# A change to a kernel

A Trainium2 kernel in raw Bass. Each change is traced through the code before it is run; then its result is given, and at the end why.

## The inputs

From the reference program:

~~~python
D_MODEL = 1024
BATCH = 1
SEQ = 256
DEPTH = 1
CHUNK = 64
D_POOL = D_MODEL // 2
POOL_WINDOWS = (2, 4, 8, 16)
POOL_GROUPS = len(POOL_WINDOWS)
POOL_GROUP_DIM = D_POOL // POOL_GROUPS
D_CONV = D_MODEL // 2
CONV_WIDTH = 3
D_IN = D_POOL + 3 * D_CONV + 2 * D_MODEL
N_KEYS = 128
N_EXPERTS = N_KEYS * N_KEYS
PEER_HEADS = 8
PEER_QUERY_DIM = 256
PEER_HALF = PEER_QUERY_DIM // 2
PEER_TOPK = 16
PEER_TOKEN_BLOCK = 128
RMS_EPS = 1e-6
HEAD_DIM = 64
MIX_WIDTH = D_MODEL
RWKV_WIDTH = MIX_WIDTH // 2
MOBA_WIDTH = MIX_WIDTH - RWKV_WIDTH
RWKV_HEADS = RWKV_WIDTH // HEAD_DIM
MOBA_HEADS = MOBA_WIDTH // HEAD_DIM
DECAY_LORA = max(32, int(round(1.8 * D_MODEL ** 0.5 / 32)) * 32)
AAA_LORA = max(32, int(round(1.8 * D_MODEL ** 0.5 / 32)) * 32)
GATE_LORA = max(32, int(round(0.6 * D_MODEL ** 0.8 / 32)) * 32)
RWKV_LN_EPS = 64e-5
RWKV_PROJ = 3 * RWKV_WIDTH + DECAY_LORA + AAA_LORA + GATE_LORA
MOBA_PROJ = 3 * MOBA_WIDTH
IN_COLS = RWKV_PROJ + MOBA_PROJ
TOP_K = 4
def setup_inputs(seed=0):
    out = dict(first_inputs(seed))
    for name, value in second_inputs(seed + 1).items():
        if name != "x":
            out[name + "_2"] = value
    return out
def setup_inputs(seed=0):
    import zlib
    import numpy as np
    out = dict(_drawn_inputs(seed))
    spreads = {}
    factors = {'pool_scale': 2.718,
     'norm1_g_2': 3.817,
     'rwkv_w_up_2': 8.0,
     'rwkv_k_k_2': 36.216,
     'rwkv_k_a_2': 3.604,
     'rwkv_ln_g_2': 38.848,
     'rwkv_ln_b_2': 64.0,
     'q_norm_g_2': 6.982,
     'k_norm_g_2': 7.706,
     'b_router_2': 45.304,
     'b_gate_up_2': 64.0,
     'b_down_2': 190.288,
     'norm2_g_2': 8.0}
    for name, (base, spread) in spreads.items():
        noise = np.random.default_rng([zlib.crc32(name.encode()), seed]).standard_normal(out[name].shape)
        drawn = base * np.exp(spread * noise) if base else spread * noise
        out[name] = __import__('jax').numpy.asarray(drawn.astype(out[name].dtype))
    for name, factor in factors.items():
        out[name] = (out[name] * factor).astype(out[name].dtype)
    return out
~~~

## The kernel

This version passes the check below. Parts that the changes do not touch are left out, as marked.

~~~python
from contextlib import ExitStack
import numpy as np
import concourse.bass as bass
from concourse import mybir
F32 = mybir.dt.float32
U32 = mybir.dt.uint32
I32 = mybir.dt.int32
ALU = mybir.AluOpType
ACT = mybir.ActivationFunctionType
AX_X = mybir.AxisListType.X
P = 128
D = 1024
# ... lines 13 to 45 left out
MBANK = ((4, 5), (6, 7))
V_BANK = (4, 5)
# ... lines 48 to 74 left out
    for tt in range(TT):
# ... lines 76 to 184 left out
def build(nc, xd, stream, colsd, matsd, rowsd, badad, expert_uv, w_gate_up, w_down, bias_moe, out):
    with ExitStack() as ctx:
# ... lines 187 to 197 left out
        ident = sb("ident", [P, P])
        ones = sb("ones", [P, P])
# ... lines 200 to 204 left out
        before = sb("before", [P, P])
# ... lines 206 to 214 left out
        psum = ctx.enter_context(nc.psum_tensor("psum", [P, 8, 512], F32))
# ... lines 216 to 247 left out
        S = area(4096, TT, HP, NK)
# ... lines 249 to 344 left out
        shifted_col = peer_g[:, 0, 4 * NC:4 * NC + 15].unsqueeze(2)
# ... lines 346 to 353 left out
        vec_step = sem("vec_step")
# ... lines 355 to 386 left out
        v_done = sem("v_done")
# ... lines 388 to 507 left out
        def _(sp):
# ... lines 509 to 561 left out
        def _(pool):
# ... lines 563 to 573 left out
            make(pool.memset(ident[:], 0.0))
            make(pool.memset(ones[:], 1.0))
            make(pool.affine_select(out=ident[:], in_=ident[:], compare_op=ALU.not_equal, fill=1.0, base=0,
# ... lines 577 to 588 left out
            make(keep(hb, ones[:].rearrange("p (b c) -> p b c", b=2), [[-HD, 2], [0, HD]], ALU.is_ge, by_row=1))
            make(keep(hb, hb, [[HD, 2], [0, HD]], ALU.is_ge, base=HD - 1, by_row=-1))
            make(keep(before[:], ones[:], [[1, P]], ALU.is_gt, by_row=-1))
            in_chunks = [[-CL, P // CL], [0, CL]]
            for m, op in ((0, ALU.is_gt), (1, ALU.is_ge)):
                mm = full_st[:, m, :]
                make(keep(mm, ones[:], [[1, P]], op, by_row=-1))
# ... lines 596 to 598 left out
            make(keep(mm, ones[:], [[-1, P]], ALU.is_gt, by_row=1))
# ... lines 600 to 617 left out
        def _(act):
# ... lines 619 to 623 left out
            act.dma_start(brow_r[:], rowsd[:, 2 * D:2 * D + NE].to_broadcast([P, NE])).then_inc(loaded_p, 16)
# ... lines 625 to 662 left out
            for n in range(N_Z):
# ... lines 664 to 671 left out
                if n == 6:
                    act.wait_ge(p_ready, 1)
                    act.dma_start(gffn, rowsd[:, 0:D].to_broadcast([P, D])).then_inc(loaded_rows, 16)
# ... lines 675 to 721 left out
            def attention(tt):
# ... lines 723 to 725 left out
                for q, dst in enumerate((mq[tt], mk[:, :, a:b], mv[:, tt, :].rearrange("p (a t) -> p a t", a=4))):
                    yield "mb%d.1" % (2 * q + 1)
                    act.wait_ge(chunk_done, AT["mb", MB_ORDER[2 * q + 1], tt] + 1)
                    bank = MBANK[tt][q] if q < 2 else V_BANK[tt]
                    act.copy(dst, psum[:, bank, :].rearrange("p (a t) -> p a t", a=4)).then_inc(mb_out, 1)
# ... lines 731 to 835 left out
            act.dma_start(gfin, rowsd[:, D:2 * D].to_broadcast([P, D])).then_inc(loaded_rows, 16)
# ... lines 837 to 874 left out
        def _(dve):
# ... lines 876 to 1011 left out
            over_chunks(ident_c[:], ident[:])
            dve.tensor_tensor(ident2[:], ident[:, 0:HD], ident[:, HD:P], ALU.add).then_inc(gate_made, 1)
# ... lines 1014 to 1022 left out
            def selection(g):
# ... lines 1024 to 1047 left out
                def numbers(ranks):
# ... lines 1049 to 1060 left out
                    def at_place(half):
                        sh = [P, nk, TOPK]
                        return dve.tensor_tensor(eqn, pos_f[:, half, 0:nk].unsqueeze(2).to_broadcast(sh),
                                                 iota16[:].unsqueeze(1).to_broadcast(sh), ALU.is_equal)
                    def key_there(half):
                        sh = [P, nh, per, TOPK]
                        return dve.tensor_tensor(e4, e4, top_f[:, 0:nh, half, :].unsqueeze(2).to_broadcast(sh), ALU.mult)
# ... lines 1068 to 1079 left out
                ordered(dve.tensor_tensor(c4, top_s[:, 0:nh, 0, :].unsqueeze(3).to_broadcast(shape),
                                          top_s[:, 0:nh, 1, :].unsqueeze(2).to_broadcast(shape), ALU.add))
# ... lines 1082 to 1092 left out
                dve.tensor_tensor(g3, fin_s[:, 0:nh, :], fin_s[:, 0:nh, 0:1].to_broadcast([P, nh, TOPK]),
# ... lines 1094 to 1100 left out
                dve.tensor_tensor(g3, g3, gsm[:, 2 + tt, hs].unsqueeze(2).to_broadcast([P, nh, TOPK]),
# ... lines 1102 to 1112 left out
            def bank4(bank):
                return psum[:, bank, :].rearrange("p (a t) -> p a t", a=4)
# ... lines 1115 to 1151 left out
            def mixer(tt):
# ... lines 1153 to 1309 left out
                for i in range(2):
# ... lines 1311 to 1313 left out
                    mask = mask_st[:].rearrange("p a t -> p (a t)").unsqueeze(1).unsqueeze(1)
                    dve.tensor_tensor(gr[tt][:, i, :, :].rearrange("p (c b) x -> p b c x", b=2), src,
                                      mask.to_broadcast([P, 2, 4, 2 * CL]), ALU.mult).then_inc(gram_out, 1)
# ... lines 1317 to 1319 left out
                dve.tensor_tensor(si[tt][:, :, 1, :], gr[tt][:, 0, :, 0:CL], ident_c[:].unsqueeze(1).to_broadcast(sh),
                                  ALU.add).then_inc(nt_out, 1)
                dve.wait_ge(nt_mm, tt + 1)
                dve.tensor_tensor(nts[tt].rearrange("p (c b) t -> p b c t", b=2),
                                  psum[:, 2:4, 0:P].rearrange("p b (c t) -> p b c t", c=4),
                                  mask_ts[:].unsqueeze(1).unsqueeze(1).to_broadcast([P, 2, 4, CL]),
# ... lines 1326 to 1343 left out
                for j, b0 in enumerate(FG_BANK[0::2]):
# ... lines 1345 to 1347 left out
                    dve.tensor_tensor(phi[tt][:, 2 * j:2 * j + 2, :, :], f,
                                      ident2[:].unsqueeze(1).unsqueeze(1).to_broadcast([P, 2, 4, HD]),
# ... lines 1350 to 1354 left out
                for c in range(P // CL):
                    yield "st%d" % c
                    g = tt * (P // CL) + c
                    if g < NC - 1:
                        dve.wait_ge(st_mm, g + 1)
                        dve.tensor_tensor(states[g + 1], psum[:, FG_BANK[c], T:2 * T].rearrange("p (a i) -> p a i", a=4),
                                          pl[:, :, g:g + 1].to_broadcast([P, 4, HD]), ALU.mult).then_inc(st_out, 1)
# ... lines 1362 to 1405 left out
            for _ in range(FIRST_HALF):
                next(own)
            gated(1, range(4, KD))
            for _ in own:
# ... lines 1410 to 1412 left out
            for c in range(PICKS):
# ... lines 1414 to 1416 left out
                for _ in range(PIECES_BY[c] - (PIECES_BY[c - 1] if c else 0)):
# ... lines 1418 to 1430 left out
            def router_weights():
# ... lines 1432 to 1434 left out
                dve.tensor_tensor(eqe, lg, top8[:, :, 0:1].to_broadcast(sh), ALU.subtract).then_inc(wexp_in, 1)
# ... lines 1436 to 1439 left out
                ordered(dve.tensor_tensor(wts, wts, wsum[:, 1, :].unsqueeze(2).to_broadcast(sh), ALU.mult))
# ... lines 1441 to 1445 left out
            def front_out(f):
# ... lines 1447 to 1450 left out
                sc_ = evcols[:, 1, :].rearrange("p (h j) -> p j h", h=2).unsqueeze(3).to_broadcast(sh4)
                sf_ = modcols[:, 2, :].rearrange("p (h j) -> p j h", h=2).unsqueeze(3).to_broadcast(sh4)
# ... lines 1453 to 1496 left out
        def _(pe):
            def turn(n, src):
                pe.wait_ge(xn_ready[n], TT)
                for k in range(KD):
                    if k >= 4:
                        pe.wait_ge(hT_ready[n], k - 3)
                    for tt in range(TT):
                        last = pe.transpose(psum[:, 4 + k % 4, tt * P:(tt + 1) * P], src[:, tt, k * P:(k + 1) * P], ident[:])
                    last.then_inc(turned[n], 1)
            def turn_tile(n, src, tt, banks):
                pe.wait_ge(xn_ready[n], tt + 1)
                for k in range(KD):
                    last = pe.transpose(psum[:, banks[k // 4], (k % 4) * P:(k % 4 + 1) * P], src[:, k * P:(k + 1) * P],
                                        ident[:])
# ... lines 1511 to 1514 left out
            def channels(n, acts, bank):
                chunk(n)
                for c in range(2):
                    for k in range(KD):
                        if n == 0 and c == 0:
                            pe.wait_ge(hT_ready[0], k + 1)
                        last = pe.matmul(psum[:, bank, c * T:(c + 1) * T], wide(n)[:, k, c * P:(c + 1) * P],
# ... lines 1522 to 1526 left out
            def ada(i):
# ... lines 1528 to 1530 left out
                for g in range(4):
                    pe.matmul(psum[32 * g:32 * g + 32, 6 + i % 2, 0:CW], ones[:, 0:32], ada_sum[:, i % 2, g, :],
                              start=True, stop=True).then_inc(chunk_done, 1)
            def modulation(i):
# ... lines 1535 to 1537 left out
                if ADA_PARTS[i] in (2, 5):
                    for g in range(4):
                        last = pe.matmul(psum[:, g // 2, (g % 2) * CW:(g % 2 + 1) * CW],
                                         ident[:, 32 * g:32 * g + 1].to_broadcast([P, P]), mrow[:, i % 2, :],
                                         start=True, stop=True)
                else:
                    for j in range(2):
                        last = pe.transpose(psum[:, 0, j * P:(j + 1) * P], mrow[:, i % 2, j * P:(j + 1) * P], ident[:])
# ... lines 1546 to 1601 left out
            def query_block(u, i):
# ... lines 1603 to 1610 left out
                bank, o = (2 + u % 2, i * P) if u else (i // 2, i % 2 * P)
                for k in range(KD):
                    last = pe.matmul(psum[:, bank, o:o + P], wide(n)[:, k, cs], h2T[:, k, ts],
# ... lines 1614 to 1649 left out
                        last = pe.matmul(psum[o:o + 64, 6 * tt + h, :], diag[rows, c % 4, :],
                                         rows_of[b][rows, 1, h * 512:(h + 1) * 512],
                                         start=(k == 0), stop=(k == HK - 1), skip_group_check=True)
                last.then_inc(v_done, 1)
            branches(0, range(KD))
            modulation(N_PARTS - 1)
            pe.wait_ge(mod_out, 2 * N_PARTS)
            mixed_out(0)
            branches(1, range(4))
            turn_tile(1, h2[0], 0, (6, 7))
            for i in range(3):
                query_block(0, i)
            first_scores(0)
            query_block(0, 3)
            first_scores(1)
            branches(1, range(4, KD))
            mixed_out(1)
            def attention(tt):
                nkt = tt + 1
                B0, B1 = MBANK[tt]
                for p, i in enumerate(MB_ORDER):
                    n = AT["mb", i, tt]
                    half = psum[:, MBANK[tt][p // 2] if p < 4 else V_BANK[tt], (p % 2) * CW:(p % 2 + 1) * CW]
                    yield "mb%d.0" % p
                    if p == 0:
                        pe.wait_ge(hT_ready[2], KD + 4 * tt)
                        if tt:
                            pe.wait_ge(hT_more, 4)
                    chunk(n)
                    if p == 4:
                        pe.wait_ge(mb_out, 3 * tt + 1)
                    for c in range(2):
                        if c:
                            yield "mb%d.1" % p
                        if i >= 4:
                            for k in range(4 * c, 4 * c + 4):
                                last = pe.matmul(half, hT3[tt][:, k, :], wide(n)[:, k, :], start=(k == 0), stop=(k == KD - 1),
                                                 skip_group_check=True)
                        else:
                            for k in range(KD):
                                last = pe.matmul(half[:, c * P:(c + 1) * P], wide(n)[:, k, c * P:(c + 1) * P],
                                                 hT3[tt][:, k, :], start=(k == 0), stop=(k == KD - 1), skip_group_check=True)
                    last.then_inc(chunk_done, 1)
                yield "msum"
                pe.wait_ge(msq_ready, tt + 1)
                pe.wait_ge(mb_out, 3 * tt + 2 if tt else 3)
                for i in range(2):
                    last = pe.matmul(psum[:, MBANK[tt][i], :], headblk[:], msq[tt][:, i, :], start=True, stop=True)
                last.then_inc(msum_mm, 1)
                heads = 4 // nkt
                for j in range(nkt):
                    yield "mscore%d" % j
                    pe.wait_ge(mqk_ready, 2 * (tt + 1))
                    if j:
                        pe.wait_ge(sc_read, tt + j)
                    for i in range(heads):
                        c = heads * j + i
                        for par in range(2):
                            rows = slice(HD * par, HD * par + HD)
                            last = pe.matmul(psum[:, MBANK[tt][par], i * nkt * P:(i + 1) * nkt * P], mq[tt][rows, c, :],
                                             mk[rows, c, 0:nkt * P], start=True, stop=True)
                    last.then_inc(sc_mm, 1)
                for par in range(2):
                    yield "mturn%d" % par
                    pe.wait_ge(prob_ready, 2 * tt + par + 1)
                    if par and tt:
                        pe.wait_ge(prT_ready, 2 * tt + 1)
                    for c in range(4):
                        for kt in range(nkt):
                            at = (c * nkt + kt) * P
                            last = pe.transpose(psum[:, MBANK[tt][0 if tt else par] + at // 512, at % 512:at % 512 + P],
                                                sc[tt][:, 4 * par + c, kt * P:(kt + 1) * P], ident[:])
                    last.then_inc(pr_mm, 1)
                yield "att"
                pe.wait_ge(prT_ready, 2 * tt + 2)
                for c in range(4):
                    for kt in range(nkt):
                        for par in range(2):
                            h = 2 * c + par
                            last = pe.matmul(psum[HD * par:HD * par + HD, B0, c * P:(c + 1) * P],
# ... lines 1730 to 1737 stand in the diff
                    for k in range(KD):
                        last = pe.matmul(psum[:, 3, 0:NE], modcols[:, 2, k:k + 1].to_broadcast([P, P]),
                                         mats[:, M_ROUTER + k * NE:M_ROUTER + (k + 1) * NE],
                                         start=(k == 0), stop=(k == KD - 1))
                    last.then_inc(router_mm, 1)
                for p, i in enumerate(RW_ORDER):
                    n = AT["rw", i, tt]
                    half = psum[:, 2 + p // 2 % 2, (p % 2) * CW:(p % 2 + 1) * CW]
                    for c in range(2):
                        yield "rw%d.%d" % (p, c)
                        if c == 0:
                            if p == 0:
                                pe.wait_ge(hT_ready[2], KD + 4 * tt)
                                if tt:
                                    pe.wait_ge(hT_more, 4)
                            if p == 2 and tt == 0:
                                pe.wait_ge(wr_out, 1)
                            chunk(n)
                            if p >= 4 and p % 2 == 0:
                                pe.wait_ge(rw_out, 4 * tt + p // 2 - 1)
                        if i < N_RW - 1:
                            for k in range(KD):
                                last = pe.matmul(half[:, c * P:(c + 1) * P], wide(n)[:, k, c * P:(c + 1) * P],
                                                 hT3[tt][:, k, :], start=(k == 0), stop=(k == KD - 1), skip_group_check=True)
                        else:
                            w = slot(n)[:, 0:KD * LAST].rearrange("p (k c) -> p k c", k=KD)
                            for k in range(4 * c, 4 * c + 4):
                                last = pe.matmul(half[0:LAST, 0:P], w[:, k, :], hT3[tt][:, k, :], start=(k == 0),
                                                 stop=(k == KD - 1), skip_group_check=True)
                    last.then_inc(chunk_done, 1)
                    if p == 3:
                        yield "lora"
                        pe.wait_ge(lora_in, 3 * tt + 1)
                        for c in range(4):
                            for i, rows in ((0, slice(0, 64)), (1, slice(64, 128))):
                                last = pe.matmul(psum[:, i, c * P:(c + 1) * P], mats[rows, M_LORA + c * P:M_LORA + (c + 1) * P],
                                                 ps[tt][rows, 12, :], start=True, stop=True)
                                if c == 3:
                                    last.then_inc(lora_mm, 1)
                    if p == 5:
                        yield "ksum"
                        pe.wait_ge(ksq_ready, tt + 1)
                        pe.wait_ge(sig_out, 9 * tt + 4)
                        pe.matmul(psum[:, 0, :], headblk[:], t1[tt].rearrange("p a t -> p (a t)"), start=True,
                                  stop=True).then_inc(ksum_mm, 1)
                yield "bonus"
                pe.wait_ge(rkk_ready, 4 * (tt + 1))
                pe.wait_ge(sig_out, 9 * tt + 8)
                pe.matmul(psum[:, 1, :], headblk[:], t2[tt].rearrange("p a t -> p (a t)"), start=True,
                          stop=True).then_inc(bon_mm, 1)
                yield "gup"
                pe.wait_ge(lora_in, 3 * tt + 3)
                pe.wait_ge(rw_out, 4 * (tt + 1))
                for c in range(4):
                    o = psum[:, 2, c * P:(c + 1) * P]
                    pe.matmul(o, mats[:, M_GUP + c * P:M_GUP + (c + 1) * P], ps[tt][:, 13, :], start=True, stop=False)
                    last = pe.matmul(o, mats[0:LAST, M_GUP + W2 + c * P:M_GUP + W2 + (c + 1) * P], ps[tt][0:LAST, 14, :],
                                     start=False, stop=True)
                last.then_inc(lora_mm, 1)
                yield "tok"
                pe.wait_ge(tilde, tt + 1)
                pe.wait_ge(sig_out, 9 * tt + 9)
                for i, src in enumerate((ar[tt][:, :, 0, :], bt[tt], kt_[tt], ps[tt][:, 8:12, :])):
                    for c in range(4):
                        last = pe.transpose(psum[:, i, c * P:(c + 1) * P], src[:, c, :], ident[:])
                    last.then_inc(tok_mm, 1)
                def chunk_rows(ch):
                    return slice(CL * ch, CL * ch + CL)
                for i, src in enumerate((bt[tt], kt_[tt])):
                    yield "gram%d" % i
                    if i == 0 and tt == 0:
                        pe.wait_ge(ym_ready, 1)
                    if i == 0 and tt:
                        pe.wait_ge(mb_out, 3 * TT)
                    if i:
                        pe.wait_ge(tok_ready, 4 * tt + 4)
                    for c in range(4):
                        for ch in range(P // CL):
                            ts = chunk_rows(ch)
                            for par in range(2):
# ... lines 1818 to 1831 left out
                def within(bank, lhs, rhs, w):
                    for h in range(NH):
                        b, at = bank + h * w // W2, h * w % W2
# ... lines 1835 to 1854 left out
                        pe.wait_ge(ix_out, 4 * tt + lv - 2)
                    within(0, t_src, (begun, both, both, inverse, inverse)[lv - 1],
                           2 * CL if lv in (2, 3) else CL).then_inc(ps_mm, 1)
                def heads_of(t):
                    return t.rearrange("p (h c) -> p h c", h=NH)
                v_tok = heads_of(tok[tt][:, 3, :])
                yield "z1"
                pe.wait_ge(ix_out, 4 * tt + 4)
                within(0, gr[tt][:, 1, :, 0:CL], lambda ts, h: v_tok[ts, h, :], HD).then_inc(wu_mm, 1)
                yield "wu"
                pe.wait_ge(wu_out, 3 * tt + 1)
                for h in range(NH):
                    for ch in range(P // CL):
                        ts = chunk_rows(ch)
                        last = pe.matmul(psum[ts, 1 + h // 4, h % 4 * P:h % 4 * P + P], si[tt][ts, h, 1, :],
                                         az[tt][ts, h, :, :], start=True, stop=True)
                    if h % 4 == 3:
                        last.then_inc(wu_mm, 1)
                for c in range(4):
                    yield "fg%d" % c
                    pe.wait_ge(wu_out, 3 * tt + 3)
                    for i in range(3):
                        for ch in range(P // CL):
                            rows = slice(CL * ch, CL * ch + CL)
                            for par in range(2):
                                h = 2 * c + par
                                hs = slice(h * HD, (h + 1) * HD)
                                x, y = ((wu[tt][rows, h, 0:HD], tok[tt][rows, 1, hs]),
                                        (tok[tt][rows, 1, hs], wu[tt][rows, h, HD:P]),
                                        (tok[tt][rows, 2, hs], tok[tt][rows, 3, hs]))[i]
                                at = (T if i else 0) + c * HD
                                last = pe.matmul(psum[HD * par:HD * par + HD, FG_BANK[ch], at:at + HD], x, y, start=(c == 0 and i == 0),
                                                 stop=False, skip_group_check=True)
                                if c == 3 and i == 2 and par:
                                    last.then_inc(fg_mm, 1)
                def by_chunk(off, lhs, rhs, first):
                    for c in range(4):
                        for ch in range(P // CL):
                            ts = chunk_rows(ch)
                            for par in range(2):
                                last = pe.matmul(psum[HD * par:HD * par + HD, Y_BANK[ch], off + c * CL:off + (c + 1) * CL],
                                                 lhs[ts, 2 * c + par, :], rhs[ts, 2 * c + par, :],
                                                 start=first(c), stop=False, skip_group_check=True)
                    return last
                for ch in range(P // CL):
                    yield "st%d" % ch
                    g = tt * (P // CL) + ch
                    if g < NC - 1:
                        pe.wait_ge(fg_out, 2 * tt + ch // 2 + 1)
                        if g:
                            pe.wait_ge(st_out, g)
                        for c in range(4):
                            for par in range(2):
                                rows = slice(HD * par, HD * par + HD)
                                at = T + c * HD
                                last = pe.matmul(psum[rows, FG_BANK[ch], at:at + HD], phi[tt][rows, ch, c, :],
                                                 states[g][rows, c, :], start=False, stop=True, skip_group_check=True)
                        last.then_inc(st_mm, 1)
                    if ch == 2:
                        yield "q2"
                        by_chunk(0, wu[tt][:, :, 0:HD], gr[tt][:, 0, :, CL:], lambda c: c == 0)
                        yield "yp"
                        by_chunk(P, v_tok, gr[tt][:, 1, :, CL:], lambda c: False)
                        by_chunk(P, wu[tt][:, :, HD:P], gr[tt][:, 0, :, CL:], lambda c: False).then_inc(yp_mm, 1)
                yield "ys"
                pe.wait_ge(q2_out, 2 * tt + 2)
                for ch in range(P // CL):
                    if tt * (P // CL) + ch:
                        pe.wait_ge(st_out, tt * (P // CL) + ch)
                    ts = chunk_rows(ch)
                    for c in range(4):
                        for par in range(2):
                            rows = slice(HD * par, HD * par + HD)
                            last = pe.matmul(psum[rows, Y_BANK[ch], P + c * CL:P + (c + 1) * CL],
                                             states[tt * (P // CL) + ch][rows, c, :], qt[tt][rows, c, ts],
                                             start=False, stop=True, skip_group_check=True)
                    if ch % 2:
                        last.then_inc(ys_mm, 1)
                yield "ln1"
                pe.wait_ge(ys_out, 2 * tt + 2)
# ... lines 1935 to 1945 stand in the diff
                                         wide(AT["o2", n, tt])[:, k, :], start=False, stop=(k == 3), skip_group_check=True)
# ... lines 1947 to 1952 stand in the diff
                        last = pe.transpose(psum[:, m, k % 4 * P:(k % 4 + 1) * P], xres[:, tt, at:at + 2 * P - 1:2], ident[:])
                    last.then_inc(turned[3], 1)
                if tt:
                    pe.wait_ge(picks_ready, 1)
                    pe.wait_ge(ym_ready, TT)
                    pe.matmul(psum[:, 6, 0:NE], before[:], picks[:, 0, :], start=True, stop=True)
                    pe.matmul(psum[:, 6, NE:3 * NE].rearrange("p (a e) -> p a e", a=2), ones[:],
                              picks[:, 0:1, :].to_broadcast([P, 2, NE]), start=True, stop=False, skip_group_check=True)
                yield "route"
                for k in range(KD):
                    if k == 0:
                        pe.wait_ge(wr_out, 1 + KD)
                    if k % 4 == 0:
                        pe.wait_ge(hT_ready[3], 2 * tt + k // 4 + 1)
                    last = pe.matmul(psum[:, 3, 0:NE], hT4[:, k, :], mats[:, M_ROUTER + k * NE:M_ROUTER + (k + 1) * NE],
                                     start=(k == 0), stop=(k == KD - 1))
                last.then_inc(router_mm, 1)
            def output(tt):
                for n in range(N_O2):
                    yield "om%d" % n
                    chunk(AT["o2", n, tt])
                    if n == 0:
                        pe.wait_ge(ym_ready, tt + 1)
                        if tt == 0:
                            pe.wait_ge(ys_out, 2)
                    for k in range(4):
                        pe.matmul(psum[:, OUT_BANK[tt] + n // 2, (n % 2) * CW:(n % 2 + 1) * CW], ymT[tt][:, k, :],
                                  wide(AT["o2", n, tt])[:, 4 + k, :], start=(n % 2 == 0 and k == 0), stop=False,
                                  skip_group_check=True)
            first = [started(attention(0)), started(mixer(0)), started(output(0))]
            for c in range(PICKS):
                weighted(c)
                if c in BLOCK_OF:
                    query_block(*BLOCK_OF[c])
                if c == TURN_AT:
                    turn_tile(1, h2[1], 1, (4, 5))
                if c in SCORED_AT:
                    key_scores(SCORED_AT[c])
# ... lines 1991 to 1996 stand in the diff
                      skip_group_check=True).then_inc(router_mm, 1)
            pe.wait_ge(loaded_b, 16)
            def front_gather(f, frees=False):
                pe.wait_ge(oh_ready, f + 1)
                for tt in range(TT):
                    for h in range(2):
                        last = pe.matmul(psum[CAP * h:CAP * h + CAP, 2, :], oh[:, tt, :], xn4[:, tt, h * 512:(h + 1) * 512],
                                         start=(tt == 0), stop=(tt == TT - 1))
                        if frees and tt == h == 0:
                            last.then_inc(chunk_done, 1)
                last.then_inc(g_mm, 1)
            def biases(f):
                pe.wait_ge(sel_ready, f + 1)
                for i, h in ((0, 0), (1, 1), (2, 0), (0, 1), (1, 0), (2, 1)):
                    rows, half = slice(NE * i, NE * i + NE), slice(CAP * h, CAP * h + CAP)
                    pe.matmul(psum[half, (0, 1, 5)[i], :], sel_e[rows], bmoe[rows, h * 512:h * 512 + 512],
                              start=True, stop=False, skip_group_check=True)
            def front_turn(f):
                pe.wait_ge(xs_ready, f + 1)
                for j in range(4):
                    at = j // 2 * 2 * P + j % 2
                    last = pe.transpose(psum[:, 3, j * P:(j + 1) * P], xs[:, at:at + 2 * P - 1:2], ident[:])
                last.then_inc(xt_mm, 1)
            def expert(it, f, pair):
                pe.wait_ge(xT_ready, f + 1)
                for kt in range(GU_CHUNKS):
                    if kt % 2 == 0:
                        both = pair(kt // 2)
                    w = both[:, kt % 2, :]
                    x = xT[:, kt % 4, CAP * (kt // 4):CAP * (kt // 4) + CAP]
                    for gu in range(2):
                        for h in range(2):
                            at = gu * FF + h * 512
                            last = pe.matmul(psum[CAP * h:CAP * h + CAP, gu, :], x, w[:, at:at + 512],
                                             start=False, stop=(kt == GU_CHUNKS - 1), skip_group_check=True)
                    if kt % 2 and kt < GU_CHUNKS - 1:
                        last.then_inc(chunk_done, 1)
                last.then_inc(gu_mm, 1)
                pe.wait_ge(sct_ready, it + 1)
                front_gather(f + 1, frees=True)
                pe.wait_ge(gu_read, it + 1)
                biases(f + 1)
                pe.wait_ge(act_ready, it + 1)
                pe.wait_ge(acc_done, it * TT + 1)
                for j in range(4):
                    last = pe.transpose(psum[:, 4, j * P:(j + 1) * P], ag[:, j:j + 4 * P - 3:4], ident[:])
                last.then_inc(at_mm, 1)
                front_turn(f + 1)
                pe.wait_ge(ohw_ready, it + 1)
                for tt in range(TT):
                    last = pe.transpose(psum[:, 2, tt * P:(tt + 1) * P], ohw[:, tt, :], ident[:])
                last.then_inc(sct_mm, 1)
                pe.wait_ge(actT_ready, it + 1)
                for q in range(DN_CHUNKS):
                    if q % 2 == 0:
                        both = pair(GU_PAIRS + q // 2)
                    w = both[:, q % 2, :]
                    for i in range(2):
                        kt = 2 * q + i
                        a_in = act_t[:, kt % 4, CAP * (kt // 4):CAP * (kt // 4) + CAP]
                        for h in range(2):
                            last = pe.matmul(psum[CAP * h:CAP * h + CAP, 5, :], a_in,
                                             w[:, i * D + h * 512:i * D + h * 512 + 512],
                                             start=False, stop=(kt == KD - 1), skip_group_check=True)
                    if q % 2 and q < DN_CHUNKS - 1:
                        last.then_inc(chunk_done, 1)
                last.then_inc(y_mm, 1)
                pe.wait_ge(sct_ready, it + 2)
                pe.wait_ge(ye_ready, it + 1)
                pe.wait_ge(xT_ready, f + 2)
                for tt in range(TT):
                    for h in range(2):
                        rows = slice(CAP * h, CAP * h + CAP)
                        last = pe.matmul(psum[:, (6, 3)[tt] + h, :], sct[rows, tt, :], ye[rows, :],
                                         start=True, stop=True)
                        if tt == 0 and h == 0:
                            last.then_inc(chunk_done, 1)
                    last.then_inc(sum_mm, 1)
            def first_pass(rounds, m0):
                def pair(q):
                    m = m0 + q
                    on, before = pair_in(m % PLACES)
                    pe.wait_ge(on, rounds * (16 * ROUND * E_PAIRS // PLACES) + (before + 16 * (m // PLACES + 1)))
                    return place(m % PLACES)
                return pair
            def further(it):
                def pair(q):
                    at = last_pass_place(q)
                    on, before = pair_in(at)
                    pe.wait_ge(on, it * 16 + (before + 16 * (((NE - 1) * E_PAIRS + q) // PLACES + 1 - (NE - 1))))
                    return place(at)
                return pair
            def front(p):
# ... lines 2090 to 2096 stand in the diff
                    expert(p * NE + e, p * (NE + 1) + e, further(p * NE + e))
            front(0)
            for e in range(AHEAD):
                expert(e, e, first_pass(0, e * E_PAIRS))
            with pe.Fori(0, (NE - AHEAD) // ROUND) as i:
                for k in range(AHEAD, AHEAD + ROUND):
                    expert(i * ROUND + k, i * ROUND + k, first_pass(i, k * E_PAIRS))
            further_passes(pe, experts)
def kernel(**inputs):
    from concourse import bacc
    from concourse.bass_utils import run_bass_kernel_spmd
    a = {n: np.asarray(v) for n, v in inputs.items()}
    f = np.float32
    def chunks(w):
        n = w.shape[1] // CW
        return w.reshape(KD, P, n, CW).transpose(2, 1, 0, 3).reshape(n, P, CHUNK)
    def branch(w):
        return w.reshape(4, P, 2, 512).transpose(2, 1, 0, 3).reshape(2, P, CHUNK)
    pool_b, conv_b = branch(a["w_branch_pool"][0]), branch(a["w_branch_conv"][0])
    keys = a["sub_keys"][0].reshape(HP, NK, P).transpose(2, 0, 1).reshape(1, P, CHUNK)
    w2 = a["w_in_2"][0]
    whole = RW - LAST
    last = np.concatenate([w2[:, whole:RW].reshape(KD, P, LAST).transpose(1, 0, 2).reshape(P, KD * LAST),
                           np.zeros((P, CHUNK - KD * LAST), f)], axis=1)[None]
    w2 = np.concatenate([w2[:, RW:], w2[:, :whole]], axis=1)
    paired = np.arange(D).reshape(KD // 2, P, 2).transpose(0, 2, 1).reshape(D)
    ada_at = np.arange(6 * D).reshape(6, D)
    ada_at[3:5] = ada_at[3:5][:, paired]
    ada_at = ada_at.reshape(-1)
    w_ada = chunks(a["w_ada_2"][0][:, ada_at])
    parts = {
        "z": chunks(a["w_in"][0]), "br": np.concatenate([pool_b[0:1], conv_b[0:1], pool_b[1:2], conv_b[1:2]]),
        "o1": chunks(a["w_out"][0]), "q": chunks(a["w_q"][0]), "keys": keys,
        "ada": np.concatenate([w_ada[4 * i:4 * i + 4] for i in ADA_PARTS]),
        "mb": chunks(w2[:, :MB]), "rw": np.concatenate([chunks(w2[:, MB:]), last]), "o2": chunks(a["w_out_2"][0])}
    stream = np.stack([parts[kind][n] for kind, n in LAID])
    def column(v, n):
        v = v.reshape(-1)
        return np.concatenate([v, np.zeros(n * P - v.size, f)]).reshape(n, P).T
    vectors = {
        "g_mix": a["g_mix"], "pool_scale": a["pool_scale"], "conv_w": a["conv_w"], "norm1_g": a["norm1_g_2"],
        "mu": a["rwkv_mu_2"], "w0": a["rwkv_w0_2"], "a0": a["rwkv_a0_2"], "k_k": a["rwkv_k_k_2"],
        "k_a": a["rwkv_k_a_2"], "r_k": a["rwkv_r_k_2"], "ln_g": a["rwkv_ln_g_2"], "ln_b": a["rwkv_ln_b_2"],
        "q_g": np.tile(a["q_norm_g_2"].reshape(-1), 2), "k_g": np.tile(a["k_norm_g_2"].reshape(-1), 2),
        "norm2_g": a["norm2_g_2"].reshape(-1)[paired], "c": a["c_2"]}
    cols = np.concatenate([column(vectors[n], COLS[n][1]) for n in COLS], axis=1)
    group = a["pool_group_w"][0].transpose(1, 0, 2).reshape(P, 512)
    lora = np.concatenate([a["rwkv_w_up_2"][0], a["rwkv_a_up_2"][0]], axis=0)
    gup = np.concatenate([a["rwkv_g_up_2"][0], np.zeros((2 * P - 160, W2), f)]).reshape(2, P, W2)
    gup = gup.transpose(1, 0, 2).reshape(P, 2 * W2)
    router = a["w_router_2"][0][paired].reshape(KD, P, NE).transpose(1, 0, 2).reshape(P, KD * NE)
    mats = np.concatenate([group, lora, gup, router], axis=1)
    rows = np.concatenate([a["g_ffn"].reshape(-1), a["g_final"].reshape(-1), a["b_router_2"].reshape(-1)])[None]
    bada = a["b_ada_2"].reshape(-1)[ada_at].reshape(N_PARTS, 4, CW)[list(ADA_PARTS)].transpose(1, 0, 2).reshape(4, N_PARTS * CW)
    expert_uv = np.concatenate([a["expert_u"][0], a["expert_v"][0]], axis=1)
    bg = a["b_gate_up_2"][0]
    bias_moe = np.concatenate([bg[:, :FF], bg[:, FF:], a["b_down_2"][0]], axis=0)
    arrays = {
        "x": a["x"][0], "stream": stream, "cols": cols, "mats": mats, "rows": rows, "bada": bada,
        "expert_uv": expert_uv, "w_gate_up": a["w_gate_up_2"][0],
        "w_down": a["w_down_2"][0], "bias_moe": bias_moe}
    arrays = {n: np.ascontiguousarray(v) for n, v in arrays.items()}
    nc = bacc.Bacc("TRN2", target_bir_lowering=False, num_devices=1)
    args = [nc.dram_tensor("in_" + n, v.shape, mybir.dt.from_np(v.dtype), kind="ExternalInput").ap()
            for n, v in arrays.items()]
    out = nc.dram_tensor("out", (T, D), F32, kind="ExternalOutput").ap()
    build(nc, *args, out)
    r = run_bass_kernel_spmd(nc, [{"in_" + n: v for n, v in arrays.items()}], core_ids=[0])
    return r.results[0]["out"].reshape(1, T, D)
~~~

## The check

Each version is built for the chip and then run in the instruction-level simulator with its race detector on. The run must end, and the outputs must be finite and agree with the reference within bounds. A version can fail by a data race, a semaphore race, a deadlock, NaN or inf, wrong values, a read of memory that it has not written, or a refusal by the build. The simulator fills memory that was never written with NaN and refuses most reads of bytes that still belong to an earlier tile. The race detector takes semaphore waits and drains, with what follows from them, as order. Queue order serves between TensorE's matmuls and transposes, except in the row-tile case below; on another engine it does not order a compute instruction's write after an earlier compute instruction's read, whatever the distance. It also counts as data races, when nothing orders them, two engines on one PSUM bank and 32-partition quadrant, reads included; two matmuls from different row tiles of one tiling mode into one bank and quadrant; and two Pool instructions in which different Q7 cores both read or both write the same 16 partitions, the cores being counted from each operand's start partition. A wait on an engine's compute instruction covers its earlier compute instructions. Most reads of SBUF or PSUM bytes last written under another tensor's name are refused, padding included.

## Change 1, to the kernel above

~~~diff
--- before.py
+++ after.py
@@ -1730,8 +1730,14 @@
                                              mv[:, kt, h * HD:(h + 1) * HD], prT[tt][par][:, c, kt, :],
                                              start=(kt == 0), stop=(kt == nkt - 1), skip_group_check=True)
                 last.then_inc(pv_mm, 1)
+            def idle_products(n, bank):
+                for _ in range(n):
+                    pe.matmul(psum[:, bank, :].rearrange("p (a c) -> p a c", a=4), ident[:],
+                              ones[:].unsqueeze(1).to_broadcast([P, 4, P]), start=True, stop=True)
             def mixer(tt):
                 yield "turn"
+                if tt:
+                    idle_products(10, 6)
                 turn_tile(2, xn3[tt], tt, (0, 1))
                 if tt == 0:
                     yield "wr"
@@ -1935,11 +1941,15 @@
                 pe.matmul(psum[:, 0, :], headblk[:], yT[tt].rearrange("p a t -> p (a t)"), start=True,
                           stop=True).then_inc(ln_mm, 1)
                 yield "ln2"
+                if tt:
+                    idle_products(1, 1)
                 pe.wait_ge(ln_sq, tt + 1)
                 pe.matmul(psum[:, 2, :], headblk[:], dsq[tt].rearrange("p a t -> p (a t)"), start=True,
                           stop=True).then_inc(ln_mm, 1)
                 for n in range(N_O2):
                     yield "or%d" % n
+                    if tt and n == 0:
+                        idle_products(6, 1)
                     pe.wait_ge(y_done, tt + 1)
                     for k in range(4):
                         last = pe.matmul(psum[:, OUT_BANK[tt] + n // 2, (n % 2) * CW:(n % 2 + 1) * CW], yT[tt][:, k, :],
@@ -1947,6 +1957,8 @@
                     last.then_inc(chunk_done, 1)
                 for m in range(2):
                     yield "tn%d" % m
+                    if tt and m:
+                        idle_products(1, 2)
                     pe.wait_ge(xn_ready[3], 2 * tt + m + 1)
                     for k in range(4 * m, 4 * m + 4):
                         at = k // 2 * 2 * P + k % 2
@@ -1991,6 +2003,7 @@
                 up_to(c + PE_LAG, first)
             to_end(first)
             to_end([started(attention(1)), started(mixer(1)), started(output(1))])
+            idle_products(2, 7)
             pe.wait_ge(picks_ready, TT)
             pe.matmul(psum[:, 6, NE:2 * NE], before[:], picks[:, 1, :], start=False, stop=True, skip_group_check=True)
             pe.matmul(psum[:, 6, 2 * NE:3 * NE], ones[:], picks[:, 1, :], start=False, stop=True,
@@ -2090,7 +2103,9 @@
                 f0 = p * (NE + 1)
                 biases(f0)
                 front_gather(f0)
+                idle_products(1, 7)
                 front_turn(f0)
+                idle_products(3, 7)
             def experts(p):
                 front(p)
                 with pe.Fori(0, NE) as e:
~~~

### Trace

1. The diff by hunk.
 - `idle_products(n, bank)` is new: n matmuls with `start=True` over a whole PSUM bank, reading `ident` and `ones`, with no wait and no increment.
 - `mixer(1)`, "turn": 10 products into bank 6, ahead of `turn_tile(2, ...)`.
 - `mixer(1)`, "ln2": 1 product into bank 1, ahead of the `ln_sq` wait.
 - `mixer(1)`, "or0": 6 products into bank 1, ahead of the `y_done` wait.
 - `mixer(1)`, "tn1": 1 product into bank 2, ahead of the `xn_ready[3]` wait.
 - After the second `to_end`: 2 products into bank 7.
 - `front(p)`: 1 product into bank 7 after the gather, 3 more after `front_turn`.

2. Operand legality. The output `psum[:, bank, :]` viewed as [128, 4, 128] is 512 fp32, which is 2048 bytes, exactly one bank. The moving operand is `ones` broadcast to [128, 4, 128], also 512 columns. `ident` is 128 by 128. Both are SBUF fp32 operands, made by Pool under those names and already used by `turn` and `ada`. A broadcast moving operand already occurs with `picks`. Legality closes.

3. What the helper does to a bank. Each product has `start=True`, so it clears the bits of the whole bank in all four quadrants and overwrites every column. It is therefore harmless only where the bank's data is dead and every reader has finished. The helper waits for nothing, so each order must come from a wait already on the PE queue.

4. Bank 1 at "ln2", tt = 1. Earlier bank 1 users include the bonus product, the `tok` transposes and the `wu` products. `pe.wait_ge(wu_out, 3 * tt + 3)`, value 6, precedes the `fg` steps and covers the `wu` evacuation. "ln1" has passed `pe.wait_ge(ys_out, 2 * tt + 2)`, value 4. Attention tt = 1 stays in banks 6, 7 and 5. The values of `FG_BANK`, `Y_BANK` and `OUT_BANK` are left out, but the "ys" and "ln1" waits sit after the state and output reads. If `OUT_BANK[1]` contained bank 1, the later `tn1` transpose would share it. Apart from the wait for its chunk, `om` at tt = 1 waits only for `ym_ready`, and that wait releases 6 and 7. No fault follows here.

5. Bank 1 at "or0". Six more products enter the same bank. The next useful write is the `m = 1` transpose group, which overwrites its columns after the idle work in TensorE order. The first `ln` product is in bank 0 and the second in bank 2, so neither is touched.

6. Bank 2 at "tn1". The second `ln` result was written there. `pe.wait_ge(y_done, tt + 1)`, value 2, was passed in "or0". The normalised output cannot be done before that variance has been read. The bank 2 product is ordered and closes.

7. Bank 7 after the final `to_end`. Attention's use of bank 7 ends before `ym_ready` reaches 2, which is waited in `output(1)` and again before `picks`. If `OUT_BANK[1]` is 6, the projection also uses bank 7; its residual read precedes `xn_ready[3]` = 4, waited in "tn1". The live counts are at bank 6, columns 0 to 3*NE, and bank 7 is separate from them. This closes.

8. Bank 7 in `front(p)`. For p = 0 the first `sum_mm` use comes later. `expert` writes sums at `(6, 3)[tt] + h`, so tt = 0, h = 1 is bank 7. For a later pass, the previous sum must be read before the idle product. `biases(f0)` waits for `sel_ready` and `front_gather(f0)` for `oh_ready`, both ahead of it. Whether those increments follow the previous accumulation lies in omitted lines. A new pass's front stands after the previous pass in program order, so no break is shown.

9. Bank 6 at "turn", the remaining place. Question: is bank 6 dead there? The weighted products write `psum[o:o + 64, 6 * tt + h, :]`. For tt = 0 these are banks 0 and 1; for tt = 1 they are banks 6 and 7. Then `last.then_inc(v_done, 1)` hands the sum to its reader. The last picks therefore leave half 0 of token tile 1 in bank 6.

10. The PE order around that is `weighted(c)` for the last c, `up_to(c + PE_LAG, first)`, `to_end(first)`, then `to_end([started(attention(1)), started(mixer(1)), ...])`. `mixer(1)` now issues ten bank 6 products and only then enters `turn_tile(2, xn3[1], 1, (0, 1))`, whose first line is `pe.wait_ge(xn_ready[n], tt + 1)`, value 2. `xn3[1]` is the norm of the residual that includes the bank 6 sum, so that wait is what proves the sum was read. It stands after the idle writes.

11. Could another wait supply the order? Before the change, the next bank 6 writer was `attention(1)` p = 0, behind `hT_ready[2]` at KD + 4 and `hT_more` at 4, both downstream of `xn_ready[2]`. The tail of `first` waits on tile 0 results: `y_done` 1, `xn_ready[3]` 2, `hT_ready[3]` 2. None needs tile 1's sum by data. They would cover the read only if the reader's queue placed it before those tile 0 instructions; that placement is in omitted lines. No printed wait ties bank 6's reader to the ten products.

12. Consequence. A reader released by `v_done` and ten TensorE writes can meet in bank 6, in all four quadrants. The Trainium skill's PSUM page says that two engines on the same bank and quadrant collide, with no arbitration. If the write wins, the sum becomes all ones and the values are wrong too, but the unordered access is reported first. No semaphore count changes, so no deadlock or semaphore race arises.

13. Weighing. The bank 1, 2 and late bank 7 products sit behind waits implying their readers are done, with the later-pass front partly unseen. The ten bank 6 products sit ahead of the wait that protected tile 1's weighted sum. The forecast is a data race on bank 6, with the unseen queue placement of the reader as the main chance of a pass.

Verdict before the run: it fails with a data race (chance of passing: 36 in 100).

### Result

The version failed with a data race.

~~~text
PsumBankConflict: PSUM bank conflict (core 0): DVE READ(psum) and the earlier PE WRITE(psum) both use PSUM bank 6, partitions 0-31, and nothing orders them: the earlier instruction is PE instruction #2875 and engine DVE is only synchronized with PE instructions through #2866.
Prior Instruction I-9458 :  PE Matmult out=[dt.float32@psum_set+3072:[[4096, 128], [1, 512]]] in=[dt.float32@ones_set:[[128, 128], [0, 4], [1, 128]], dt.float32@ident_set:[[128, 128], [1, 128]]] start_tensor_calc=True stop_tensor_calc=True tile_size=(128, 128) tile_position=(0, 0) 
Current Instruction I-5569 : DVE TensorTensor wait:S[v_done]>=256 out=[dt.float32@xres_set+1024:[[2048, 128], [1, 512]]] in=[dt.float32@xres_set+1024:[[2048, 128], [1, 512]], dt.float32@psum_set+3072:[[4096, 128], [1, 512]]] op=AluOpType.add  update:S[vec_step]++1
~~~

## Trying a fix

Steps 9 to 11 found it: the DVE add of bank 6 into `xres` is released by `v_done` 256 and synchronized with PE only through #2866; matmul #2875 is an idle product. Bank 0 serves without waiting: `route` in `mixer(0)` passed `hT_ready[3]` 2 after its last transposes.

~~~diff
--- before.py
+++ after.py
@@ -1738,5 +1738,5 @@
                 yield "turn"
                 if tt:
-                    idle_products(10, 6)
+                    idle_products(10, 0)
                 turn_tile(2, xn3[tt], tt, (0, 1))
                 if tt == 0:
~~~

All ten products stay ahead of `xn_ready[2]`, but leave the weighted sum alone. Bank 0 last held the `tn0` transposes, whose evacuation `hT_ready[3]` likely signals, and `turn_tile` overwrites it next in queue order. No count changes. The remaining risk is an unseen reader of bank 0, or a second conflict on bank 1 or bank 7 that the first one hid. Chance of passing: 84 in 100.

The patched version passed the check.

The pass confirms that moving the ten products to bank 0 cures the conflict, in the simulator's check and not on a chip. All ten stay ahead of `xn_ready[2]`, with no wait added and no part of the change given up. That bank 0 is dead there rests on left-out lines: which read raises `hT_ready[3]` is not printed. The other idle products passed in the same run; none was tested alone.

## Why change 1 failed

The rule, from the check and the message, is that two engines on one PSUM bank and quadrant need an order, reads included. Before the change, `xn_ready[2]` at 2 in `turn_tile` and `hT_ready[2]` at KD + 4 in `attention(1)`, both likely downstream of the add, kept PE off bank 6.

A chip can be harmed, since nothing keeps the two accesses apart: by the Trainium skill's PSUM page a read that collides mostly returns wrong data, and a product that lands first replaces the sum with ones.

The trace in hindsight. The trace's forecast was right, and steps 9 to 11 decided it.

Steps 4 and 7 rested on the unprinted values of `OUT_BANK`, `FG_BANK` and `Y_BANK`, and step 8 on unprinted lines about a later pass. The program order that step 8 falls back on orders TensorE's own instructions; it does not show that another engine has finished reading bank 7. Step 11 left open where the reader stands on its queue; the failing run settles that no other wait covers the add.

The failing run did not settle the products in banks 1, 2 and 7. The patched version keeps them as change 1 wrote them, and the check found no fault in them. Why each is safe still rests partly on left-out lines.

To carry over. When filler matmuls with no wait are put ahead of an existing `wait_ge`, check for each target bank that its data is no longer wanted and that another engine's last access, read or write, is proved done by a wait already passed on the TensorE queue, not by the one that follows.
